# A change to a kernel

A Trainium2 kernel in raw Bass. Each change is traced through the code before it is run; then its result is given, and at the end why.

## The inputs

From the reference program:

~~~python
D_MODEL = 1024
BATCH = 1
SEQ = 256
DEPTH = 2
GRID_W = 64
N_HEADS = 16
HEAD_DIM = D_MODEL // N_HEADS
MAX_WIN_ROWS = 8
WIN_COLS = 16
COL_QBLOCK = 16
COL_BAND = COL_QBLOCK + WIN_COLS
NEG_INF = -1e30
CONV_WIDTH = 3
PEER_HEADS = 8
PEER_N_KEYS = 128
PEER_N_EXPERTS = PEER_N_KEYS * PEER_N_KEYS
PEER_TOPK = 16
PEER_KEY_DIM = 256
PEER_HALF_DIM = PEER_KEY_DIM // 2
PEER_TOK_CHUNK = 128
N_MIXERS = 2
RMS_EPS = 1e-6
HEAD_DIM_2 = 64
ROPE_THETA = 10000.0
NORM_EPS = 1e-6
Q_BLOCK = 128
NEG_INF_2 = -1e30
FORCE_SELECT = 1e9
NSA_HEADS = 8
NSA_KV_GROUPS = 2
NSA_HEADS_PER_GROUP = NSA_HEADS // NSA_KV_GROUPS
NSA_CMP_LEN = 32
NSA_CMP_STRIDE = 16
NSA_SEL_LEN = 64
NSA_SEL_TOPK = 16
NSA_WINDOW = 512
NSA_BRANCHES = 3
MOBA_HEADS = 8
MOBA_BLOCK = 256
MOBA_TOPK = 3
MEM_LEN = 256
MEM_HEADS = 4
RET_HEADS = 4
RET_QK_DIM = D_MODEL // RET_HEADS
RET_V_DIM = 2 * D_MODEL // RET_HEADS
RET_CHUNK = 128
NSA_Q_W = NSA_HEADS * HEAD_DIM_2
NSA_KV_W = NSA_KV_GROUPS * HEAD_DIM_2
def setup_inputs(seed=0):
    out = dict(first_inputs(seed))
    for name, value in second_inputs(seed + 1).items():
        if name != "x":
            out[name + "_2"] = value
    return out
def setup_inputs(seed=0):
    import zlib
    import numpy as np
    out = dict(_drawn_inputs(seed))
    spreads = {}
    factors = {'norm_ffn': 4.047,
     'l0_norm_g_2': 8.0,
     'l0_nsa_gate_b_2': 8.0,
     'l0_cmp_pe_k_2': 8.0,
     'l0_cmp_pe_v_2': 3.538,
     'l1_norm_g_2': 2.773,
     'l1_w_mem_kv_2': 3.07,
     'mem_norm_g_2': 8.0,
     'final_norm_g_2': 2.791}
    for name, (base, spread) in spreads.items():
        noise = np.random.default_rng([zlib.crc32(name.encode()), seed]).standard_normal(out[name].shape)
        drawn = base * np.exp(spread * noise) if base else spread * noise
        out[name] = jnp.asarray(drawn.astype(out[name].dtype))
    for name, factor in factors.items():
        out[name] = (out[name] * factor).astype(out[name].dtype)
    return out
~~~

## The kernel

This version passes the check below. Parts that the changes do not touch are left out, as marked.

~~~python
import math
from contextlib import ExitStack
import numpy as np
import concourse.bass as bass
from concourse import mybir
F32 = mybir.dt.float32
F32R = mybir.dt.float32r
BF16 = mybir.dt.bfloat16
U32 = mybir.dt.uint32
I32 = mybir.dt.int32
ALU = mybir.AluOpType
ACT = mybir.ActivationFunctionType
AX = mybir.AxisListType.X
P = 128
SEQ, D = 256, 1024
TT = SEQ // P
KT = D // P
CHUNK = 512
# ... lines 19 to 21 left out
ROWS, GRID_W, WIN_COLS, MAX_WIN_ROWS = 4, 64, 16, 8
NA_HEADS, HEAD = 16, 64
PEER_HEADS, N_KEYS, TOPK = 8, 128, 16
HP = 2 * PEER_HEADS
HK = PEER_HEADS * TOPK
NSA_HEADS, NSA_GROUPS = 8, 2
CMP_LEN, CMP_STRIDE = 32, 16
N_CMP = (SEQ - CMP_LEN) // CMP_STRIDE + 1
MOBA_HEADS, MEM_HEADS = 8, 4
RET_HEADS, RET_QK, RET_V = 4, 256, 512
# ... lines 32 to 48 left out
L_QT, L_KT, L_V, L_BIAS, L_O, L_OT = 0, 2048, 4096, 6144, 14336, 16384
P_LOW = 16384
P_QT, P_SC, P_KEYS, P_TOP = P_LOW, P_LOW + 4096, P_LOW + 8192, P_LOW + 10240
# ... lines 52 to 59 left out
O_DECAY = 22016
O_YT = O_ROPED
UNIT = 1024
UKT = 2
RAW, SPLIT = 4, 2
# ... lines 65 to 80 left out
class Jobs:
    RINGS = {"all": range(8), "projection": range(4), "other": range(4, 8)}
    def __init__(self):
        self.at = {}
        self.bank, self.turn, self.own = [], [], []
        self.filled, self.told = [0] * 8, [0] * 8
        self.next = {ring: 0 for ring in self.RINGS}
    def add(self, name, count=1, own=True, ring="all"):
        for _ in range(count):
            b = self.RINGS[ring][self.next[ring] % len(self.RINGS[ring])]
            self.next[ring] += 1
            self.at.setdefault(name, []).append(len(self.bank))
            self.bank.append(b)
            self.turn.append(self.filled[b])
            self.filled[b] += 1
            self.told[b] += own
            self.own.append(self.told[b] if own else None)
    def of(self, name, k=0):
        return self.at[name][k]
CAUSAL = ("nsa_s", "nsa_w", "moba")
def key_tiles(family, t):
    return t + 1 if family in CAUSAL else TT
def weight_tiles(family):
    return [(kt, t) for kt in range(TT) for t in range(TT) if kt < key_tiles(family, t)]
LAG = {"S": 0, "T": 2, "O": 3}
def attention_order(heads):
    return [(kind, s - lag) for s in range(heads + LAG["O"]) for kind, lag in LAG.items() if 0 <= s - lag < heads]
# ... lines 108 to 122 left out
ODD_PLAN = {
# ... lines 124 to 128 left out
    (8, 1): [("ret_S", 0)],
    (9, 3): [("silu", 0), ("ret_S", 1)], (10, 0): [("ret_O", 0)],
    (10, 3): [("silu", 1), ("ret_S", 2)], (11, 0): [("ret_O", 1)],
    (11, 3): [("silu", 2), ("ret_S", 3)], (12, 0): [("ret_O", 2)],
# ... lines 133 to 138 stand in the diff
for _s in range(NSA_HEADS * 2 + MOBA_HEADS + MEM_HEADS + LAG["O"]):
    _c = 4 + _s // 4
    EVEN_PLAN.setdefault((_c, _s % 4) if _c < len(EVEN_CHUNKS) else (len(EVEN_CHUNKS), 0), []).append(("ev", _s))
for _s in range(MEM_HEADS + LAG["O"]):
    ODD_PLAN.setdefault((5 + _s // 4, _s % 4), []).append(("om", _s))
def build(nc, d, out):
    ctx = ExitStack()
    with ctx:
# ... lines 147 to 149 left out
        def sem(name):
            if name not in sems:
                sems[name] = ctx.enter_context(nc.semaphore(name))
            return sems[name]
        place_at = [(nc.sbuf_base + 63) // 64 * 64]
        def place(name, shape, dt=F32, at=None):
            size = math.prod(shape[1:]) * (2 if dt == BF16 else 4)
            if at is None:
                at = place_at[0]
# ... lines 159 to 165 left out
        wh, wl = place("wh", [P, SPLIT, UNIT], F32R), place("wl", [P, SPLIT, UNIT], F32R)
        arena = place("arena", [P, ARENA])
        aux = place("aux", [P, 7232])
        ident = place("ident", [P, P])
        gains = place("gains", [P, len(NORMS), KT])
        small = place("small", [P, 64])
# ... lines 172 to 186 left out
        na_out = parts("na_out", L_OT, KT)
# ... lines 188 to 191 left out
        x_in = [xh, xl]
        at = place_of["aux"]
        lanes = place("lanes", [P, N_KEYS], BF16, at)
# ... lines 195 to 218 left out
        def aux_view(off, *shape):
            n = math.prod(shape)
            names = "abcd"[:len(shape)]
            v = aux[:, off:off + n]
            if len(shape) == 1:
                return v
            return v.rearrange(f"p ({' '.join(names)}) -> p {' '.join(names)}",
                               **{c: s for c, s in zip(names[1:], shape[1:])})
        J = Jobs()
        units = []
        first_unit, chunk_end = {}, {}
        def weight(name, w, cols, order=None):
            first_unit[name], chunk_end[name] = len(units), []
            for c in order or range(-(-cols // CHUNK)):
                c0 = c * CHUNK
                n = min(CHUNK, cols - c0)
# ... lines 235 to 247 stand in the diff
        weight("conv_out", d["conv_w_out"], D)
        weight("query1", d["peer_w_query"][1], 2048)
        experts(1)
        weight("mem0", d["l0_w_mem_kv_2"], 512)
        weight("mem1", d["l1_w_mem_kv_2"], 512)
        weight("even_in", d["l0_w_in_2"], EVEN_W)
# ... lines 254 to 262 stand in the diff
        J.add("norm_mem", 4, ring="projection"); J.add("mem0", 2, own=False); J.add("mem1", 2, own=False)
        EV, OM = attention_order(sum(n for _, n in SEC)), attention_order(MEM_HEADS)
        def add_jobs(name, chunks, plan):
            for c in range(chunks + 1):
                if c < chunks:
                    J.add(name, 2, own=False, ring="projection")
                for u in range(KT // UKT):
                    for kind, k in plan.get((c, u), ()):
# ... lines 271 to 282 left out
        unit_of = {}
# ... lines 284 to 286 left out
        def bank(j):
            return banks[J.bank[j]]
        filled = [sem(f"bank{b}_filled") for b in range(8)]
        read = [sem(f"bank{b}_read") for b in range(8)]
        def wait_filled(eng, j):
            if j in unit_of:
                eng.wait_ge(units_used, unit_of[j])
            else:
                eng.wait_ge(filled[J.bank[j]], J.own[j])
        def wait_read(eng, j):
            eng.wait_ge(read[J.bank[j]], J.turn[j] + 1)
        counts = {}
        def count(name):
            counts[name] = counts.get(name, 0) + 1
            return counts[name]
        const_loaded = sem("const_loaded")
        N_CONST = 12
        norm_loaded = sem("identity_and_gains_loaded")
        x_loaded = sem("x_loaded")
        landed = [sem(f"raw{s}_landed") for s in range(RAW)]
# ... lines 307 to 313 stand in the diff
        squared, scale_ready = sem("norm_squared"), sem("norm_scale_ready")
        exponent = sem("exponent_set")
        summed, row_scale = sem("norm_summed"), sem("norm_row_scale")
        ret_shifted = sem("ret_variance_shifted")
        ret_var, ret_scale = sem("ret_variance"), sem("ret_scale")
        scores_shifted, weights_ready = sem("scores_shifted"), sem("weights_ready")
        top_ready, top_exp = sem("top_ready"), sem("top_exp")
        top_split = sem("choices_split")
        onehots, first_weighted = sem("onehots_ready"), sem("first_keys_weighted")
        products, weighted = sem("router_products"), sem("experts_weighted")
        held, late_weighted = sem("router_weights_held"), sem("late_experts_weighted")
        gelu_done = sem("gelu_done")
        g_high, g_low = sem("gated_high"), sem("gated_low")
        y_ready = sem("gated_y_ready")
        roped = sem("roped")
        cmp_ready, cmp_exp_in, cmp_exp = sem("cmp_ready"), sem("cmp_exp_in"), sem("cmp_exp")
        tables = sem("rope_tables")
        stored_out = sem("output_stored")
        nsa_gate = sem("nsa_gate")
        silu_done = sem("silu_done")
        ret_ready = sem("ret_scores_ready")
        conv_ready = sem("conv_ready")
        final_ready = sem("final_ready")
        gate_in = sem("gate_in")
        angle_ready = sem("angle_ready")
        def unit_wait(base, i):
            return i * 4 + base
        def split_groups():
            order, n = {}, 0
            for name, count_ in (("norm_attn", 4), ("na_oT", 4), ("norm_peer0", 4), ("norm_conv", 4), ("conv", 4),
                                 ("norm_peer1", 4), ("norm_mem", 4), ("norm_even", 4), ("even_yT", 5),
                                 ("norm_odd", 4), ("odd_yT", 9)):
                order[name] = n
                n += count_
            return order
# ... lines 349 to 354 stand in the diff
        inv_freq = aux_view(4160, ROPES)
        cmp_small = aux_view(4320, 320)
        squares = aux_view(0, 4, 512)
        scale = aux_view(2048, TT, P)
# ... lines 359 to 361 left out
        EQ, EMQ, EMK, EEQ, EKC, EVC, EKS, EKW = 0, 4, 8, 12, 14, 15, 16, 18
# ... lines 363 to 371 left out
        for name, n in SEC:
            for h in range(n):
                r, g = (h % 2) * HEAD, h // 4
                if name in ("nsa_s", "nsa_w"):
                    kt = (EKS if name == "nsa_s" else EKW) + g
# ... lines 377 to 388 left out
        na_q, na_k = view(L_QT, KT, SEQ), view(L_KT, KT, SEQ)
        na_v, na_o = view(L_V, TT, D), view(L_O, TT, D)
        na_bias = view(L_BIAS, NA_HEADS, TT, SEQ)
        na_heads = [("na", h, half(na_q, h, 0, SEQ), half(na_k, h, 0, SEQ),
# ... lines 393 to 396 left out
        head_base = {"na": 0, "ev": NA_HEADS, "om": NA_HEADS + len(ev_heads)}
# ... lines 398 to 425 left out
        decay = view(O_DECAY, RET_HEADS, SEQ)
# ... lines 427 to 443 left out
        def _(sp):
            for t in range(TT):
                sp.dma_start(resid[:, t, :], d["x"][t * P:(t + 1) * P, :]).then_inc(x_loaded, 16)
            def load(n):
# ... lines 448 to 450 left out
                dst = raw[:, n % RAW, 0:kts * cols].rearrange("p (k n) -> p k n", k=kts)
                sp.dma_start(dst, src).then_inc(landed[n % RAW], 16)
            n = 0
            while n < len(units):
# ... lines 455 to 459 left out
                for name in ("w_upT", "w_down"):
                    with sp.Fori(0, N_KEYS // RAW) as i:
                        for k in range(RAW):
                            sp.wait_ge(lo_ready, unit_wait(n + k - RAW + 1, i))
# ... lines 464 to 472 left out
        def _(pool):
            def const(dst, src):
                pool.dma_start(dst, src).then_inc(const_loaded, 16)
            pool.dma_start(ident[:], d["c_ident"]).then_inc(norm_loaded, 16)
            pool.dma_start(gains[:], d["gains"]).then_inc(norm_loaded, 16)
            def row_scales():
                n = count("norm_p")
                pool.wait_ge(squared, 4 * n)
                pool.tensor_tensor(small[:, 4:6], small[:, 0:4:2], small[:, 1:4:2], ALU.add).then_inc(summed, 1)
                pool.wait_ge(summed, 2 * n - 1)
                pool.tensor_scalar(small[:, 4:6], small[:, 4:6], D * EPS, None, ALU.add).then_inc(summed, 1)
                pool.wait_ge(summed, 2 * n)
                pool.tensor_tensor(small[:, 6:8], small[:, 4:6], small[:, 58:60], ALU.pow).then_inc(row_scale, 1)
# ... lines 486 to 492 stand in the diff
            const(gate_b[:], d["gate_b"].partition_broadcast(P))
            const(pe_k[:], d["pe_k"])
            const(pe_v[:], d["pe_v"])
            for dup in range(2):
                const(w2k[dup * HEAD:(dup + 1) * HEAD, 0, :], d["w2_k"])
# ... lines 498 to 503 stand in the diff
                    pool.dma_start(d["dbg"][RES[name] - 1], resid[:]).then_inc(sem("dbg"), 16)
            for layer, done in enumerate(("wo", "conv")):
                row_scales()
                pool.dma_start(view(P_KEYS, HP, N_KEYS), d["keysT"][layer])\
                    .then_inc(extra_loaded["keys"], 16)
                pool.wait_ge(x_low, XG[f"norm_peer{layer}"] + 4)
                pool.dma_start(lanes[:], d["c_lanes"].partition_broadcast(P)).then_inc(extra_loaded["lanes"], 16)
                dump(done)
                if layer == 1:
                    pool.wait_ge(units_used, first_unit["down1"] + HALF)
                    for t in range(TT):
                        pool.dma_start(view(0, TT, D)[:, t, :], d["mem"][t * P:(t + 1) * P, :])\
                            .then_inc(extra_loaded["mem"], 16)
                    pool.wait_ge(weighted, QUADS * (layer + 1))
                    pool.dma_start(gain_bc, d["norm_final"].partition_broadcast(P)).then_inc(extra_loaded["gain"], 16)
# ... lines 519 to 521 left out
            pool.dma_start(inv_freq, d["c_inv_freq"].partition_broadcast(P)).then_inc(extra_loaded["masks"], 16)
            pool.dma_start(causal, d["c_causal"]).then_inc(extra_loaded["masks"], 16)
            pool.dma_start(cmp_mask, d["c_cmp_mask"]).then_inc(extra_loaded["masks"], 16)
            row_scales()
            for kv in "kv":
                for g in range(NSA_GROUPS):
                    pool.dma_start(w1[kv][g * HEAD:(g + 1) * HEAD], d[f"w1_{kv}"])\
                        .then_inc(extra_loaded["cmpw"], 16)
# ... lines 530 to 543 left out
        def _(pe):
            at = [0]
            def take(name, k):
                j = J.of(name, k)
                assert j == at[0], (name, k, j, at[0])
                at[0] += 1
                if J.turn[j]:
                    pe.wait_ge(read[J.bank[j]], J.turn[j])
                return j
            def done(ins, j):
                ins.then_inc(filled[J.bank[j]], 1)
            unit = [0]
            def split_ready(name, n):
                pe.wait_ge(x_low, XG[name] + n)
            def norm(name, src=resid):
                for g in range(4):
                    j = take(f"norm_{name}", g)
                    t, k0 = g % 2, (g // 2) * 4
# ... lines 562 to 567 left out
            def norm_parts(name):
                return lambda k0: split_ready(f"norm_{name}", 2 if k0 < 4 else 4)
            def project(name, forms, lhs, tiles=KT, k=0, after=lambda u: None, ready=None):
                for form in forms:
                    js = [take(name, k), take(name, k + 1)]
                    k += 2
                    for k0 in range(0, tiles, UKT):
# ... lines 575 to 579 left out
                        for part in range(2):
                            pe.wait_ge((hi_ready, lo_ready)[part], n + 1)
                            for kk in range(UKT):
                                kt = k0 + kk
# ... lines 584 to 603 left out
                        last.then_inc(units_used, 1)
                        unit[0] += 1
                        after(k0 // UKT)
            def transposes(name, groups, ready):
                for k, group in enumerate(groups):
                    j = take(name, k)
                    ready(k)
# ... lines 611 to 616 stand in the diff
                    j = take(name, k)
                    family, _, qT, kT, v = heads[a]
                    if kind == "S":
                        for t in range(TT):
                            keys = key_tiles(family, t) * P
                            last = pe.matmul(bank(j)[:, t * SEQ:t * SEQ + keys], lhsT=qT[:, t * P:(t + 1) * P],
                                             rhs=kT[:, 0:keys], start=True, stop=True)
                    elif kind == "T":
# ... lines 625 to 638 stand in the diff
                project(f"query{layer}", "TTTT", x_in, ready=norm_parts(f"peer{layer}"))
                qT = view(P_QT, HP, SEQ)
                keys = view(P_KEYS, HP, N_KEYS)
                pe.wait_ge(extra_loaded["keys"], 16 * (layer + 1))
                for k in range(8):
# ... lines 644 to 655 left out
                def up(t, i=0):
# ... lines 657 to 660 left out
                    for part in range(2):
                        pe.wait_ge((hi_ready, lo_ready)[part], unit_wait(n + 1, i))
# ... lines 663 to 799 left out
            def odd_steps(c, u):
                for kind, k in ODD_PLAN.get((c, u), ()):
# ... lines 802 to 820 left out
                    elif kind == "ret_O":
# ... lines 822 to 824 left out
                        for t in range(TT):
                            j = take("ret_O", TT * k + t)
                            for kt in range(t + 1):
                                last = pe.matmul(bank(j)[:, :], lhsT=ret_buf[:, k % 2, t if kt == 0 else 2, :],
                                                 rhs=od_proj[:, kt, ODD["rv"] + k * RET_V:ODD["rv"] + (k + 1) * RET_V],
                                                 start=(kt == 0), stop=(kt == t))
                            done(last, j)
                    elif kind == "om":
                        if k == 0:
# ... lines 834 to 850 stand in the diff
            project("conv_in", "TTTTTT", x_in, ready=norm_parts("conv"))
            project("conv_out", "NN", conv_out, ready=lambda k0: split_ready("conv", k0 // 2 + 1))
            norm("peer1")
            peer(1)
# ... lines 855 to 875 left out
        def _(act):
            def step(ins):
                ins.then_inc(act_step, 1)
                act.wait_ge(act_step, count("act"))
            def evac(dst, j, src=None, func=ACT.Copy, scale=1.0):
                wait_filled(act, j)
                act.activation(dst, bank(j)[:, :] if src is None else src, func, scale=scale).then_inc(read[J.bank[j]], 1)
                wait_read(act, j)
            issued = [0]
            def high(n, i=0):
                kts, cols = (1, UNIT) if units[n] is None else units[n][1:]
                act.wait_ge(landed[n % RAW], i * 16 + 16 * (n // RAW + 1))
                if n >= SPLIT:
                    act.wait_ge(units_used, unit_wait(n - SPLIT + 1, i))
                act.activation(wh[:, n % SPLIT, 0:kts * cols], raw[:, n % RAW, 0:kts * cols], ACT.Copy)\
                    .then_inc(hi_ready, 1)
            def highs(end, ahead=SPLIT):
# ... lines 893 to 900 stand in the diff
                        wait_filled(act, j)
                        act.activation(dst[0][:, 2 * g:2 * g + 2, :].rearrange("p a b -> p (a b)"), bank(j)[:, :],
                                       ACT.Copy).then_inc(x_high, 1)
                    else:
                        act.wait_ge(x_whole, whole(g)[0])
                        act.activation(whole(g)[1], whole(g)[2], ACT.Copy).then_inc(x_high, 1)
            def norm_split(name, dst=x_in):
                t0 = NORM_ORDER.index(name) * 4
                def whole(g):
                    t, k0 = g % 2, (g // 2) * 4
# ... lines 911 to 913 left out
            def norm(src, ready, then=None):
                for p in range(4):
                    ready(p + 1)
                    c, t = p // 2, p % 2
                    act.activation(squares[:, p], src[:, t, c * 512:(c + 1) * 512], ACT.Square,
                                   accum_out=small[:, 2 * t + c:2 * t + c + 1]).then_inc(squared, 1)
                if then:
                    highs(first_unit[then])
            def attention(name, order, heads, base, some=None):
                for kind, a in order if some is None else [order[k] for k in some]:
                    n, family = base + a, heads[a][0]
# ... lines 925 to 941 stand in the diff
                for k in range(8):
                    highs(unit_of[J.of(f"query{layer}", k)])
                    evac(qT[:, 2 * k:2 * k + 2, :].rearrange("p a b -> p (a b)"), J.of(f"query{layer}", k))
                sc = view(P_SC, TT, HP, N_KEYS)
# ... lines 946 to 950 left out
                def gelu(t, i=0):
                    act.wait_ge(units_used, unit_wait(u0 + t + 1, i))
                    dst = acts[:, bass.ds(i * 4 + t, 1), :].rearrange("p a b -> p (a b)")
                    act.activation(dst, banks[t % 2][:, 0:SEQ], ACT.Gelu).then_inc(gelu_done, 1)
                def tiles(t0, t1):
# ... lines 956 to 966 left out
                def late_gelu(t):
                    n = QUAD * quads_before(t)
                    act.wait_ge(units_used, u0 + t + 1)
# ... lines 970 to 976 left out
                def weigh_first(q):
# ... lines 978 to 980 left out
                    for c in range(QUAD):
                        c0 = q * QUAD + c
                        ins = act.activation(first[:, q % RING, c, :], chosen[:, q % 2, c, :], ACT.Copy,
                                             scale=choice[:, 2, c0:c0 + 1])
# ... lines 985 to 1054 left out
            def odd_steps(c, u):
                for kind, k in ODD_PLAN.get((c, u), ()):
# ... lines 1057 to 1060 left out
                            else od_proj[:, :, ODD["ez"]:ODD["ez"] + 256]
                        act.activation(z, z, ACT.Silu).then_inc(silu_done, 1)
                    elif kind == "om":
                        attention("om", OM, om_heads, head_base["om"], head_step(OM, k))
            def updated(name):
# ... lines 1066 to 1080 stand in the diff
            norm(resid, updated("peer0"), "conv_in")
            norm_split("conv")
            cT = view(C_C, KT, SEQ)
            for h in range(2):
                for k in range(2):
# ... lines 1086 to 1133 left out
        def _(dve):
            def step(ins):
                ins.then_inc(dve_step, 1)
                dve.wait_ge(dve_step, count("dve"))
# ... lines 1138 to 1140 left out
            def read_out(ins, j):
                ins.then_inc(read[J.bank[j]], 1)
                wait_read(dve, j)
            tt, ts, stt = dve.tensor_tensor, dve.tensor_scalar, dve.scalar_tensor_tensor
            issued = [0]
            def low(n, i=0):
                kts, cols = (1, UNIT) if units[n] is None else units[n][1:]
                dve.wait_ge(hi_ready, unit_wait(n + 1, i))
                tt(wl[:, n % SPLIT, 0:kts * cols], raw[:, n % RAW, 0:kts * cols],
                   wh[:, n % SPLIT, 0:kts * cols].bitcast(F32), ALU.subtract).then_inc(lo_ready, 1)
            def lows(end, ahead=SPLIT):
# ... lines 1152 to 1159 stand in the diff
                    lo = dst[1][:, 2 * g:2 * g + 2, :].rearrange("p a b -> p (a b)")
                    tell(tt(lo, bank(j)[:, :], hi.bitcast(F32), ALU.subtract), x_low, n + 1)
                    read_out(dve.nop(), j)
            def row_scales():
                dve.wait_ge(row_scale, count("norm_v"))
# ... lines 1165 to 1169 left out
            def norm_parts(name, then=None, dst=x_in):
                i, w0, x0 = NORMS.index(name), 4 * NORM_ORDER.index(name), XG[f"norm_{name}"]
                def whole(g):
                    j = J.of(f"norm_{name}", g)
                    k0 = (g // 2) * 4
                    wait_filled(dve, j)
                    gain = gains[:, i, k0:k0 + 4].unsqueeze(2).to_broadcast([P, 4, P])
                    tell(tt(x_tmp[:, g].rearrange("p (k q) -> p k q", k=4),
                            bank(j)[:, :].rearrange("p (k q) -> p k q", k=4), gain, ALU.mult), x_whole, w0 + g + 1)
                    read_out(dve.nop(), j)
                def lower(g):
                    t, k0 = g % 2, (g // 2) * 4
                    dve.wait_ge(x_high, x0 + g + 1)
                    tell(tt(dst[1][:, k0:k0 + 4, t * P:(t + 1) * P], x_tmp[:, g].rearrange("p (k q) -> p k q", k=4),
                            dst[0][:, k0:k0 + 4, t * P:(t + 1) * P].bitcast(F32), ALU.subtract), x_low, x0 + g + 1)
                whole(0)
                whole(1)
                lower(0)
                whole(2)
                lower(1)
                if then:
                    lows(first_unit[then], 1)
                whole(3)
                lower(2)
                lower(3)
                if then:
                    lows(first_unit[then], 2)
# ... lines 1197 to 1199 left out
            def norm_rows(n):
                row_scales()
                step(ts(small[:, 6:8], small[:, 6:8], math.sqrt(D), None, ALU.mult))
                dve.wait_ge(extra_loaded["gain"], 16 * n)
# ... lines 1204 to 1209 left out
            def add_out(name):
                for k in range(4):
# ... lines 1212 to 1217 left out
                    read_out(dve.nop(), j)
            def attention(name, order, heads, base, mask, scale, finish, some=None):
                for kind, a in order if some is None else [order[k] for k in some]:
                    n = base + a
# ... lines 1222 to 1228 stand in the diff
                            for t in range(TT):
                                w = key_tiles(heads[a][0], t) * P
                                ins = stt(s[:, t, 0:w], bank(j)[:, t * SEQ:t * SEQ + w], scale, m[:, t, 0:w],
                                          ALU.mult, ALU.add)
                            read_out(ins, j)
                            for t in range(TT):
                                w = key_tiles(heads[a][0], t) * P
                                ins = dve.tensor_reduce(top[:, t:t + 1], s[:, t, 0:w], AX, ALU.max, negate=True)
                            tell(ins, scores_shifted, n + 1)
                            continue
                        src = bank(j)[:, :].rearrange("p (t k) -> p t k", t=TT)
                        if m is None:
                            read_out(ts(s, src, scale, None, ALU.mult), j)
                        else:
                            read_out(stt(s, src, scale, m, ALU.mult, ALU.add), j)
                        tell(dve.tensor_reduce(top, s, AX, ALU.max, negate=True),
                             scores_shifted, n + 1)
                    elif kind == "O":
# ... lines 1247 to 1253 stand in the diff
                u0, d0 = first_unit[f"up{layer}"], first_unit[f"down{layer}"]
                lows(u0)
                sc = view(P_SC, TT, HP, N_KEYS)
                done, tile = [0], [SPLIT]
# ... lines 1258 to 1263 left out
                at = P_TOP + TT * 3 * HK
# ... lines 1265 to 1277 left out
                part = scratch(5, HK)
# ... lines 1279 to 1414 left out
                dve.wait_ge(units_used, d0 + N_KEYS)
                for c in range(2):
                    for t in range(TT):
                        r = resid[:, t, c * CHUNK:(c + 1) * CHUNK]
# ... lines 1419 to 1440 stand in the diff
            u = view(C_U, KT, SEQ + 2)
            step(dve.memset(u[:, :, 0:1], 0.0))
            step(dve.memset(u[:, :, SEQ + 1:SEQ + 2], 0.0))
            norm("conv", "conv_in")
            cT, y = view(C_C, KT, SEQ), view(C_Y, KT, SEQ)
# ... lines 1446 to 1521 left out
            def even_steps(c, u):
                for kind, k in EVEN_PLAN.get((c, u), ()):
# ... lines 1524 to 1579 left out
                    elif kind == "cmp_softmax":
# ... lines 1581 to 1584 left out
                        for t in range(TT):
                            row = cmp_s[:, t, :, 0:N_CMP]
# ... lines 1587 to 1604 left out
            def ev_finish(a, j, r):
# ... lines 1606 to 1611 left out
                for t in range(TT):
                    o = bank(j)[:, t * HEAD:(t + 1) * HEAD]
                    if name in ("nsa_s", "nsa_w"):
                        dst = nsa_o[:, t, h * HEAD:(h + 1) * HEAD]
                        ins = stt(dst, o, r[:, t:t + 1], dst, ALU.mult, ALU.add)
                    else:
                        z = EVEN["mz" if name == "moba" else "ez"] + h * HEAD
                        dst = ev_proj[:, t, z:z + HEAD]
# ... lines 1620 to 1632 left out
            def om_finish(a, j, r):
                if a == 0:
                    dve.wait_ge(silu_done, 4)
                for t in range(TT):
                    z = ODD["ez"] + a * HEAD
                    dst = od_proj[:, t, z:z + HEAD]
                    ins = stt(dst, bank(j)[:, t * HEAD:(t + 1) * HEAD], r[:, t:t + 1], dst, ALU.mult, ALU.mult)
                read_out(ins, j)
            def odd_steps(c, u):
                for kind, k in ODD_PLAN.get((c, u), ()):
                    if kind == "rope":
# ... lines 1644 to 1646 left out
                        dst = (o_q, o_k)[k // 4][:, t, hh * 512:(hh + 1) * 512]
# ... lines 1648 to 1690 left out
def window_bias(rel_bias):
    q, k = np.arange(SEQ)[:, None], np.arange(SEQ)[None, :]
    qc, kc = q % GRID_W, k % GRID_W
    row = k // GRID_W - q // GRID_W + MAX_WIN_ROWS - 1
# ... lines 1695 to 1699 left out
def constants():
# ... lines 1701 to 1710 left out
    decay = np.where(dist[:, None] >= 0, np.exp(np.maximum(dist, 0)[:, None] * log_g[None, :, None]), 0)
# ... lines 1712 to 1755 left out
~~~

## The check

Each version is built for the chip and then run in the instruction-level simulator with its race detector on. The run must end, and the outputs must be finite and agree with the reference within bounds. A version can fail by a data race, a semaphore race, a deadlock, NaN or inf, wrong values, a read of memory that it has not written, or a refusal by the build. The simulator fills memory that was never written with NaN and refuses most reads of bytes that still belong to an earlier tile.

## Change 1, to the kernel above

~~~diff
--- before.py
+++ after.py
@@ -133,6 +133,17 @@
     (12, 3): [("silu", 3), ("ret_O", 3)],
 }
 CONV_CHUNKS = (2, 4, 0, 3, 5, 1)
+QKV_CHUNKS = (0, 2, 4, 1, 3, 5)
+WO_ORDER = ((0, 0), (1, 0), (0, 1), (1, 1), (0, 2), (0, 3), (1, 2), (1, 3))
+QKV_UNITS = 24
+NA_S = tuple(9 + a if a < 8 else 21 + (a - 8) // 2 for a in range(NA_HEADS))
+NA_T = tuple(NA_S[a] + (2 if a < 8 else 1) for a in range(NA_HEADS))
+NA_O = tuple(NA_T[a] + 1 if a < 8 else max(NA_T[a] + 1, 24) for a in range(NA_HEADS))
+NA_JOINED = (17, 20, 25, 27)
+NA = [(kind, a) for n in range(QKV_UNITS + 8) for kind, at in (("S", NA_S), ("T", NA_T), ("O", NA_O))
+      for a in range(NA_HEADS) if at[a] == n]
+def na_steps(n):
+    return [k for k, (kind, a) in enumerate(NA) if {"S": NA_S, "T": NA_T, "O": NA_O}[kind][a] == n]
 EVEN_T_TILES = (0, 1, 7, 8, 9, 2, 3, 4, 5, 6)
 EVEN_ROPED = (2, 2, 4, 6, 8, 10, 10, 12, 12, 0)
 EVEN_CHUNKS = tuple(range(-(-EVEN_W // CHUNK)))
@@ -235,13 +246,20 @@
                 for k0 in range(0, w.shape[0], UKT * P):
                     units.append((w[k0:k0 + UKT * P, c0:c0 + n].rearrange("(k p) n -> p k n", p=P), UKT, n))
                 chunk_end[name].append(len(units))
+        def weight_in(name, w, order):
+            first_unit[name] = len(units)
+            for c, u in order:
+                units.append((w[u * UKT * P:(u + 1) * UKT * P, c * CHUNK:(c + 1) * CHUNK].rearrange("(k p) n -> p k n", p=P),
+                              UKT, CHUNK))
+            chunk_end[name] = [first_unit[name] + max(i for i, (c, u) in enumerate(order) if c == chunk) + 1
+                               for chunk in range(2)]
         def experts(layer):
             first_unit[f"up{layer}"] = len(units)
             units.extend([None] * N_KEYS)
             first_unit[f"down{layer}"] = len(units)
             units.extend([None] * N_KEYS)
-        weight("qkv", d["attn_w_qkv"], 3 * D)
-        weight("wo", d["attn_w_o"], D)
+        weight("qkv", d["attn_w_qkv"], 3 * D, QKV_CHUNKS)
+        weight_in("wo", d["attn_w_o"], WO_ORDER)
         weight("query0", d["peer_w_query"][0], 2048)
         experts(0)
         weight("conv_in", d["conv_w_in"], 3 * D, CONV_CHUNKS)
@@ -254,9 +272,15 @@
         weight("even_out", d["l0_w_out_2"], D)
         weight("odd_in", d["l1_w_in_2"], ODD_W, ODD_CHUNKS)
         weight("odd_out", d["l1_w_out_2"], D)
-        NA = attention_order(NA_HEADS)
         SEC = [("nsa_s", NSA_HEADS), ("nsa_w", NSA_HEADS), ("moba", MOBA_HEADS), ("mem_e", MEM_HEADS)]
-        J.add("norm_attn", 4); J.add("qkv", 12, own=False); J.add("na", len(NA)); J.add("na_oT", 4); J.add("wo", 4, own=False)
+        J.add("norm_attn", 4)
+        for n in range(QKV_UNITS + 8):
+            if n < QKV_UNITS and n % 4 == 0:
+                J.add("qkv", 2, own=False, ring="projection")
+            elif n == QKV_UNITS:
+                J.add("wo", 4, own=False, ring="projection")
+            J.add("na", len(na_steps(n)), ring="other")
+            J.add("na_oT", NA_JOINED.count(n), ring="other")
         J.add("norm_peer0", 4); J.add("query0", 8, own=False); J.add("scores0", 8); J.add("idxT0", 2)
         J.add("norm_conv", 4); J.add("conv_in", 12, own=False); J.add("conv_out", 4, own=False)
         J.add("norm_peer1", 4); J.add("query1", 8, own=False); J.add("scores1", 8); J.add("idxT1", 2)
@@ -307,7 +331,7 @@
         hi_ready, lo_ready = sem("unit_high_ready"), sem("unit_low_ready")
         units_used = sem("units_used")
         x_whole, x_high, x_low = sem("x_whole"), sem("x_high"), sem("x_low")
-        extra_loaded = {n: sem(f"{n}_loaded") for n in ("bias", "keys", "cmpw", "decay", "gain", "mem", "masks", "lanes")}
+        extra_loaded = {n: sem(f"{n}_loaded") for n in ("bias0", "bias1", "bias2", "bias3", "keys", "cmpw", "decay", "gain", "mem", "masks", "lanes")}
         residual_ready = sem("residual_ready")
         RES = {n: i + 1 for i, n in enumerate(("wo", "peer0", "conv", "peer1", "between", "even", "odd"))}
         dve_step, act_step = sem("dve_step"), sem("act_step")
@@ -349,6 +373,14 @@
         XG = split_groups()
         s_buf = aux_view(0, 3, TT, SEQ)
         pT_buf = aux_view(1536, 2, 2 * TT, P)
+        na_s, na_pT = aux_view(0, 6, TT, SEQ), aux_view(3072, 6, 2 * TT, P)
+        def scores_of(name, n):
+            return na_s[:, n % 6] if name == "na" else s_buf[:, n % 3]
+        def turned_of(name, n):
+            return na_pT[:, n % 6] if name == "na" else pT_buf[:, n % 2]
+        def sums_of(name, n):
+            at = 38 + n % 8 * 2 if name == "na" else 16 + n % 4 * 2
+            return small[:, at:at + 2]
         gain_bc = aux_view(2560, D)
         causal = aux_view(3584, TT, SEQ)
         cmp_mask = aux_view(4096, 2, TT, 16)
@@ -486,7 +518,6 @@
             pool.memset(small[:, 58:60], -0.5).then_inc(exponent, 1)
             pool.wait_ge(exponent, 1)
             row_scales()
-            pool.dma_start(na_bias, d["na_bias"]).then_inc(extra_loaded["bias"], 16)
             const(iota[:], d["c_iota"].partition_broadcast(P))
             const(convw[:], d["conv_w"])
             const(pos_i[:], d["positions"])
@@ -498,6 +529,10 @@
                 const(w2k[dup * HEAD:(dup + 1) * HEAD, 1, :], d["w2_k"])
             const(w2v[0:HEAD, :], d["w2_v"])
             const(w2v[HEAD:P, :], d["w2_v"])
+            for g in range(4):
+                pool.wait_ge(units_used, 1 + 5 * g)
+                pool.dma_start(na_bias[:, 4 * g:4 * g + 4], d["na_bias"][:, 4 * g:4 * g + 4])\
+                    .then_inc(extra_loaded[f"bias{g}"], 16)
             def dump(name):
                 if DEBUG:
                     pool.wait_ge(residual_ready, 4 * RES[name])
@@ -611,6 +646,25 @@
                     for q, src in enumerate(group):
                         last = pe.transpose(bank(j)[:, q * P:(q + 1) * P], src, ident[:])
                     done(last, j)
+            def project_in(name, lhs, order, after, ready):
+                js = [take(name, k) for k in range(4)]
+                tiles = max(u for c, u in order) * UKT + UKT
+                for i, (c, u) in enumerate(order):
+                    n = unit[0]
+                    ready(u * UKT)
+                    w = [t[:, n % SPLIT, :].rearrange("p (k n) -> p k n", k=UKT) for t in (wh, wl)]
+                    for part in range(2):
+                        pe.wait_ge((hi_ready, lo_ready)[part], n + 1)
+                        for kk in range(UKT):
+                            kt = u * UKT + kk
+                            for xp in range(2 - part):
+                                for b in range(2):
+                                    last = pe.matmul(bank(js[2 * c + b])[:, :], lhsT=lhs[xp][:, kt, b * P:(b + 1) * P],
+                                                     rhs=w[part][:, kk, :], start=kt == 0 and part == 0 and xp == 0,
+                                                     stop=kt == tiles - 1 and part == 1, skip_group_check=True)
+                    last.then_inc(units_used, 1)
+                    unit[0] += 1
+                    after(i)
             def attention(name, order, heads, base, some=None):
                 for k in range(len(order)) if some is None else some:
                     kind, a = order[k]
@@ -625,14 +679,14 @@
                         pe.wait_ge(weights_ready, base + a + 1)
                         for q, (kt, t) in enumerate(weight_tiles(family)):
                             last = pe.transpose(bank(j)[:, q * P:(q + 1) * P],
-                                                s_buf[:, (base + a) % 3, t, kt * P:(kt + 1) * P], ident[:])
+                                                scores_of(name, base + a)[:, t, kt * P:(kt + 1) * P], ident[:])
                     else:
                         wait_read(pe, J.of(name, order.index(("T", a))))
                         for t in range(TT):
                             n = key_tiles(family, t)
                             for kt in range(n):
                                 last = pe.matmul(bank(j)[:, t * HEAD:(t + 1) * HEAD],
-                                                 lhsT=pT_buf[:, (base + a) % 2, weight_tiles(family).index((kt, t)), :],
+                                                 lhsT=turned_of(name, base + a)[:, weight_tiles(family).index((kt, t)), :],
                                                  rhs=v[kt], start=(kt == 0), stop=(kt == n - 1))
                     done(last, j)
             def peer(layer):
@@ -834,17 +888,29 @@
                             wait_read(pe, J.of("odd_T", 8))
                         attention("om", OM, om_heads, head_base["om"], head_step(OM, k))
             norm("attn")
-            project("qkv", "TTTTNN", x_in, ready=norm_parts("attn"))
-            pe.wait_ge(const_loaded, 16 * N_CONST)
-            pe.wait_ge(norm_loaded, 16 * 2)
-            for k in range(12):
-                wait_read(pe, J.of("qkv", k))
-            attention("na", NA, na_heads, head_base["na"])
-            for a in range(NA_HEADS):
-                wait_read(pe, J.of("na", NA.index(("O", a))))
-            transposes("na_oT", [[na_o[:, t, i * P:(i + 1) * P] for i in (2 * g, 2 * g + 1) for t in range(TT)]
-                                 for g in range(4)], lambda k: None)
-            project("wo", "NN", na_out, ready=lambda k0: split_ready("na_oT", k0 // 2 + 1))
+            def na_unit(n):
+                for k in na_steps(n):
+                    kind, a = NA[k]
+                    if (kind, a) == ("S", 0):
+                        pe.wait_ge(const_loaded, 16 * N_CONST)
+                        pe.wait_ge(norm_loaded, 16 * 2)
+                    if a % 8 == 0 and kind in "SO":
+                        for c in (0, 1) if kind == "S" else (2,):
+                            for i in range(2):
+                                wait_read(pe, J.of("qkv", 2 * (3 * (a // 8) + c) + i))
+                    attention("na", NA, na_heads, head_base["na"], [k])
+                for g in range(4):
+                    if NA_JOINED[g] == n:
+                        for a in range(4 * g, 4 * g + 4):
+                            wait_read(pe, J.of("na", NA.index(("O", a))))
+                        j = take("na_oT", g)
+                        for q, (i, t) in enumerate((i, t) for i in (2 * g, 2 * g + 1) for t in range(TT)):
+                            last = pe.transpose(bank(j)[:, q * P:(q + 1) * P], na_o[:, t, i * P:(i + 1) * P], ident[:])
+                        done(last, j)
+            for c in range(6):
+                project("qkv", "TTNTTN"[c], x_in, k=2 * c, ready=norm_parts("attn"), after=lambda u: na_unit(4 * c + u))
+            project_in("wo", na_out, WO_ORDER, lambda i: na_unit(QKV_UNITS + i),
+                       lambda k0: split_ready("na_oT", k0 // 2 + 1))
             norm("peer0")
             peer(0)
             norm("conv")
@@ -893,8 +959,8 @@
                 while issued[0] < min(end + ahead, len(units)):
                     high(issued[0])
                     issued[0] += 1
-            def split_x(name, dst, count_=4, whole=None):
-                for g in range(count_):
+            def split_x(name, dst, count_=4, whole=None, some=None):
+                for g in range(count_) if some is None else some:
                     n = XG[name] + g
                     if whole is None:
                         j = J.of(name, g)
@@ -925,17 +991,17 @@
                     if kind == "S":
                         act.wait_ge(scores_shifted, n + 1)
                         for t in range(TT):
-                            row = s_buf[:, n % 3, t, 0:key_tiles(family, t) * P]
+                            row = scores_of(name, n)[:, t, 0:key_tiles(family, t) * P]
                             ins = act.activation(row, row, ACT.Exp,
                                                  bias=small[:, 8 + (n % 4) * 2 + t:9 + (n % 4) * 2 + t],
-                                                 accum_out=small[:, 16 + (n % 4) * 2 + t:17 + (n % 4) * 2 + t])
+                                                 accum_out=sums_of(name, n)[:, t:t + 1])
                             if t == 0:
                                 step(ins)
                         ins.then_inc(weights_ready, 1)
                         act.wait_ge(weights_ready, n + 1)
                     elif kind == "T":
                         j, w = J.of(name, order.index(("T", a))), len(weight_tiles(family)) * P
-                        evac(pT_buf[:, n % 2].rearrange("p a b -> p (a b)")[:, 0:w], j, bank(j)[:, 0:w])
+                        evac(turned_of(name, n).rearrange("p a b -> p (a b)")[:, 0:w], j, bank(j)[:, 0:w])
             def peer(layer):
                 norm_split(f"peer{layer}")
                 qT = view(P_QT, HP, SEQ)
@@ -1066,15 +1132,18 @@
                 return lambda p: act.wait_ge(residual_ready, 4 * (RES[name] - 1) + p)
             norm(resid, lambda p: act.wait_ge(x_loaded, 16 * TT), "qkv")
             norm_split("attn")
-            for k in range(4):
-                highs(unit_of[J.of("qkv", k)])
-                evac(na_q[:, 2 * k:2 * k + 2, :].rearrange("p a b -> p (a b)"), J.of("qkv", k), scale=HEAD ** -0.5)
-            for k in range(8, 12):
-                c, t = (k - 8) // 2, k % 2
-                highs(unit_of[J.of("qkv", k)])
-                evac(na_v[:, t, c * CHUNK:(c + 1) * CHUNK], J.of("qkv", k))
-            attention("na", NA, na_heads, head_base["na"])
-            split_x("na_oT", na_out)
+            for n in range(QKV_UNITS + 8):
+                highs(first_unit["qkv"] + n + 1)
+                c = n // 4
+                if n % 4 == 3 and c in (0, 3):
+                    for k in range(2):
+                        i = 4 * (c // 3) + 2 * k
+                        evac(na_q[:, i:i + 2, :].rearrange("p a b -> p (a b)"), J.of("qkv", 2 * c + k), scale=HEAD ** -0.5)
+                elif n % 4 == 3 and c in (2, 5):
+                    for t in range(TT):
+                        evac(na_v[:, t, c // 3 * CHUNK:(c // 3 + 1) * CHUNK], J.of("qkv", 2 * c + t))
+                attention("na", NA, na_heads, head_base["na"], na_steps(n))
+                split_x("na_oT", na_out, some=[g for g in range(4) if NA_JOINED[g] == n])
             highs(unit_of[J.of("wo", 3)], 0)
             norm(resid, updated("wo"), "query0")
             peer(0)
@@ -1152,8 +1221,8 @@
                 while issued[0] < min(end + ahead, len(units)):
                     low(issued[0])
                     issued[0] += 1
-            def split_low(name, dst, count_):
-                for g in range(count_):
+            def split_low(name, dst, count_, some=None):
+                for g in range(count_) if some is None else some:
                     n, j = XG[name] + g, J.of(name, g)
                     dve.wait_ge(x_high, n + 1)
                     hi = dst[0][:, 2 * g:2 * g + 2, :].rearrange("p a b -> p (a b)")
@@ -1222,7 +1291,7 @@
                     if kind == "S":
                         j = J.of(name, order.index(("S", a)))
                         wait_filled(dve, j)
-                        s = s_buf[:, n % 3]
+                        s = scores_of(name, n)
                         m = mask(a)
                         top = small[:, 8 + (n % 4) * 2:10 + (n % 4) * 2]
                         if heads[a][0] in CAUSAL:
@@ -1247,7 +1316,7 @@
                         j = J.of(name, order.index(("O", a)))
                         r = small[:, 24 + (n % 2) * 2:26 + (n % 2) * 2]
                         dve.wait_ge(weights_ready, n + 1)
-                        step(dve.reciprocal(r, small[:, 16 + (n % 4) * 2:18 + (n % 4) * 2]))
+                        step(dve.reciprocal(r, sums_of(name, n)))
                         wait_filled(dve, j)
                         finish(a, j, r)
             def peer(layer):
@@ -1419,22 +1488,27 @@
                         updated(tt(r, banks[4 + 2 * t + c][:, :], r, ALU.add))
             dve.wait_ge(norm_loaded, 16 * 2)
             norm("attn", "qkv")
-            dve.wait_ge(const_loaded, 16 * N_CONST)
-            for k in range(4, 8):
-                j = J.of("qkv", k)
-                lows(unit_of[j])
-                wait_filled(dve, j)
-                i = 2 * (k - 4)
-                read_out(dve.tensor_copy(na_k[:, i:i + 2, :].rearrange("p a b -> p (a b)"), bank(j)[:, :]), j)
-            lows(unit_of[J.of("qkv", 11)])
-            dve.wait_ge(extra_loaded["bias"], 16)
             def na_finish(a, j, r):
                 for t in range(TT):
                     ins = ts(na_o[:, t, a * HEAD:(a + 1) * HEAD], bank(j)[:, t * HEAD:(t + 1) * HEAD], r[:, t:t + 1],
                              None, ALU.mult)
                 read_out(ins, j)
-            attention("na", NA, na_heads, head_base["na"], lambda a: na_bias[:, a], 1.0, na_finish)
-            split_low("na_oT", na_out, 4)
+            for n in range(QKV_UNITS + 8):
+                for k in na_steps(n):
+                    kind, a = NA[k]
+                    if kind == "S" and a % 4 == 0:
+                        dve.wait_ge(extra_loaded[f"bias{a // 4}"], 16)
+                    attention("na", NA, na_heads, head_base["na"], lambda a: na_bias[:, a], 1.0, na_finish, [k])
+                lows(min(first_unit["qkv"] + n + 1, first_unit["query0"] - SPLIT))
+                c = n // 4
+                if n % 4 == 3 and c in (1, 4):
+                    for k in range(2):
+                        j, i = J.of("qkv", 2 * c + k), 4 * (c // 3) + 2 * k
+                        wait_filled(dve, j)
+                        read_out(dve.tensor_copy(na_k[:, i:i + 2, :].rearrange("p a b -> p (a b)"), bank(j)[:, :]), j)
+                if n == 8:
+                    dve.wait_ge(const_loaded, 16 * N_CONST)
+                split_low("na_oT", na_out, 4, [g for g in range(4) if NA_JOINED[g] == n])
             add_out("wo")
             norm("peer0", "query0")
             peer(0)
~~~

### Trace

1. Hunks in order.
- Constants: QKV_CHUNKS, WO_ORDER, and NA_S/NA_T/NA_O step tables. `NA` is rebuilt from these.
- `weight_in` gives wo a custom unit order, and qkv gets a chunk order.
- Jobs: qkv and wo move to ring "projection" (banks 0-3), na and na_oT to ring "other" (banks 4-7).
- Semaphores: "bias" is split into bias0..3.
- Aux views: `na_s` at 0..3072 and `na_pT` at 3072..6144. Sums move to small[38:54].
- Pool: the bias DMA is split into four, each behind `units_used`.
- PE: `project_in`, and `na_unit` interleaved with the projections.
- ACT and DVE: matching loops over n = 0..31, with `some` selections. `lows` is capped.

2. Step tables. S for a=0..7 is at 9..16, T at 11..18, O at 12..19. For a=8..15, S is 21,21,22,22,23,23,24,24; T is 22,22,23,23,24,24,25,25; O is 24,24,24,24,25,25,26,26. Joins at 17, 20, 25, 27 follow the last O of each group of four (15, 19, 24, 26). The wo units with u=2 and u=3 first come at n=28 and n=29, after joins 25 and 27.

3. Does `take` keep job order? At n=4c the list adds two qkv jobs, then na steps, then na_oT. `project(..., k=2*c)` takes its pair before its first unit, and `after` runs `na_unit(4*c+u)`. At n=24 wo adds four, and `project_in` takes four before `after(0)`. The assertion holds.

4. Chunks. Positions 0..5 carry q-low, k-low, v-low, q-high, k-high, v-high, with forms "TTNTTN". ACT evacuates q at n=3 and 15 and v at 11 and 23; DVE evacuates k at 7 and 19. S0 at n=9 waits for qkv 0..3, O0 for 4,5, S8 for 6..9, O8 for 10,11. Every read of q, k and v is behind `wait_read`.

5. Could the three engines block one another? ACT at n issues high(n+2), which waits for `units_used` n+1, meaning unit n is done. DVE at n does attention first, then low(n+2). PE unit n+1 needs low(n+1), issued at DVE step n-1. At n=24 PE runs S14,S15,T12,T13,O8..O11 on four banks. O8 and O9 wait for the S banks (DVE reads them first), and O10 and O11 for the T banks, which ACT reads after exp of S14 and S15. None of those reads needs a later PE instruction. At n=31 the DVE cap is 30+2=32 units, and `norm("peer0","query0")` resumes at 32. No cycle appears.

6. Slot reuse. S14 reuses `na_s` slot 2 of head 8. DVE waits for S14 filled, which PE issues after T8. T14 at 25 overwrites `na_pT` slot 2, last read by O8 at 24; the Trainium skill (TensorE page) says matmuls complete in program order, so T14's increment covers O8. Sums have eight slots; heads 8..15 occupy all eight and head 0's was read at n=12. The bias column n%4 for head 12 follows T8's wait on `weights_ready`. These reuses are ordered.

7. Is `na_out` (L_OT = 16384) written at n=17 safe while x_in is read until n=23? The query phase writes `P_QT` at the same 16384..20480 while reading x_in, so x_in is elsewhere. Whether any constant lies in small[38:54] is decided in omitted lines.

8. `project_in`: the first matmul per bank has kt==0, part 0, xp 0, one per bank, so each start clears only its own bank. Interleaved attention starts clear banks 4-7. chunk_end is 6 and 8 relative to wo; chunk 0 is complete after index 5. Correct.

9. Bias: Pool waits for 1, 6, 11, 16 units; heads 0, 4, 8, 12 come at n=9, 13, 21, 23. Twelve constants remain counted, because the bias load was not one of them.

10. What do the later jobs on ring "all" get? Before, 4+12+48+4+4 = 72 jobs preceded norm_peer0, which is 0 mod 8. Then norm 0-3, query 4-7,0-3, scores 4-7,0-3, idxT0 at 92: banks 4 and 5. idxT1 was at 134: banks 6 and 7. Now only norm_attn (4) advances that ring: norm_peer0 4-7, query 0-7, scores 0-7, idxT0 at 24: banks 0 and 1. idxT1 is at 66: banks 2 and 3.

11. Does something use fixed banks there? Yes: `banks[t % 2][:, 0:SEQ]` is the gelu source for each up tile, and `banks[4 + 2 * t + c]` holds the down sums. Neither goes through `take`, so `read[...]` turns know nothing of them. Formerly idxT0 stood clear of banks 0 and 1. Now PE's idxT0 transposes share them with the up tiles.

12. Are the transposes among the up tiles? `tiles(t0, t1)`, `late_gelu(t)` and DVE's `tile = [SPLIT]` show up tiles running while DVE makes the router choice, whose result idxT must transpose. With `take` waiting only on `read[0]`, which scores job 0 satisfies, a transpose into bank 0 would be unordered with ACT's gelu read of bank 0, and the next up tile with the read of idxT. The Trainium skill (PSUM page) treats two engines on one bank and quadrant as a collision. The exact PE lines (663 onward) are left out, so a guard there cannot be excluded.

13. Norms on shifted banks: norm_conv follows all four residual updates through squares and scale, so reading the down sums is ordered before it. The mem jobs move to banks 4-7 under ordinary turns.

14. Weighing. The interleaved attention itself closes everywhere visible. Its riskiest access is `na_pT` slot 2 at n=25, closed by T14's filled wait. The open fault is the silent move of idxT0 onto banks 0 and 1, beside hard-coded up banks. It is likely, though not certain, to show as an unordered access in the first expert phase. The forecast is a data race, with a pass as the close alternative.

Verdict before the run: it fails with a data race (chance of passing: 46 in 100).

### Result

The version failed with a data race.

~~~text
PsumBankConflict: PSUM bank conflict (core 0): DVE READ(bank4) and the earlier PE WRITE(bank4) both use PSUM bank 4, partitions 0-31, and nothing orders them: the earlier instruction is PE instruction #12098 and engine DVE is only synchronized with PE instructions through #12076.
Prior Instruction I-9313 :  PE Matmult out=[dt.float32@bank4_set+256:[[512, 128], [1, 256]]] in=[dt.float32r@mem_in_h_74_set+256:[[2048, 128], [1, 256]], dt.float32r@wl_54_set+640:[[2048, 128], [1, 128]]] start_tensor_calc=False stop_tensor_calc=False tile_size=(128, 128) tile_position=(0, 0) 
Current Instruction I-20142 : DVE TensorTensor wait:S[units_used]>=608 out=[dt.float32@resid_49_set:[[2048, 128], [1, 512]]] in=[dt.float32@bank4_set:[[512, 128], [1, 512]], dt.float32@resid_49_set:[[2048, 128], [1, 512]]] op=AluOpType.add  update:S[residual_ready]++1
~~~

## Trying a fix

DVE's add of bank 4 for the down sums waits only for `units_used` 608, which is `d0 + N_KEYS` in layer 1. The earlier PE write reads `mem_in_h` and `wl` slot 0: it belongs to unit 608, the first of `mem0`. Formerly 72 jobs on ring "all" preceded `norm_peer0`, so `mem0` and `mem1` began at position 136, banks 0 to 3. Moving qkv, na, na_oT and wo to other rings leaves 4 jobs, so they begin at 68: banks 4 to 7. Step 13 calls that safe, but the direct reads of `banks[4 + 2 * t + c]` bypass the turns that `take` sees. Advancing the ring by 4 restores every later bank modulo 8, including `idxT0` and `idxT1` beside the hard-coded up banks; moving the mem jobs alone would not.

~~~diff
--- before.py
+++ after.py
@@ -282,4 +282,5 @@
             J.add("na", len(na_steps(n)), ring="other")
             J.add("na_oT", NA_JOINED.count(n), ring="other")
+        J.next["all"] += 4
         J.add("norm_peer0", 4); J.add("query0", 8, own=False); J.add("scores0", 8); J.add("idxT0", 2)
         J.add("norm_conv", 4); J.add("conv_in", 12, own=False); J.add("conv_out", 4, own=False)
~~~

`norm_peer0` now starts at position 8, `idxT0` at 28, `idxT1` at 70 and `mem0` at 72, the same banks as in the passing version. Skipped positions add no job, so turn counts stay exact. Rings "projection" and "other" advanced by 16 and 52, both multiples of 4, so their later banks also match. `norm_peer0` follows wo on banks 0 to 3 under ordinary turns. A left-out clash or wrong values later remain the risk. Chance of passing: 88 in 100.

The patched version passed the check.

The check reports no race once the later jobs have their former banks. The patched version was not run on a chip. The patch cures the overlap by placement and gives up no part of the interleaving. The reads of `banks[4 + 2 * t + c]` still stand outside the turns, so another ring count could bring the fault back.

## Why change 1 failed

The deciding rule comes from the code and the message: a bank used outside the turns needs its own order. DVE's reads of the down sums tell `residual_ready`, not `read[...]`, and `units_used` orders DVE after the experts but does not hold PE back. Before the change the total of earlier jobs put the mem jobs on banks 0 to 3, away from those reads.

A chip is exposed to the same fault. By the PSUM page, concurrent use of one bank and quadrant is an error, and a matmul landing first destroys a sum not yet added.

The trace in hindsight. The forecast of a data race was right, but by a wrong cause: steps 12 and 14 blamed `idxT0` on banks 0 and 1, resting on left-out PE lines. The failing run reported its race elsewhere, and the patched version moves `idxT0` back to banks 4 and 5, so its pass does not judge that placement.

Step 11 found the real mechanism, that `banks[4 + 2 * t + c]` is unknown to the turns.

Step 13 is false: "The mem jobs move to banks 4-7 under ordinary turns". Those turns do not cover the DVE reads of the down sums, and of the mem jobs norm_mem stays on ring "projection".

Step 14 is false in "in the first expert phase": the reported race is at the end of the second.

The interleaved attention closed in steps 3 to 9 also stands in the patched version.

To carry over. When jobs join or leave a shared round-robin ring of PSUM banks, recount the bank of every later job on it. Compare each with hard-coded banks whose uses the ring's semaphores do not count. Where uses by two engines meet, move the job to another bank, as the patch does, or let some other wait order the two uses.
